# A change to a kernel

A Trainium2 kernel in raw Bass. Each change is traced through the code before it is run; then its result is given, and at the end why.

## The inputs

From the reference program:

~~~python
D_MODEL = 2048
BATCH = 1
SEQ = 256
DEPTH = 1
CHUNK = 64
Q_BLOCK = 128
MIX_WIDTH = D_MODEL
EPS = 1e-6
MLA_HEADS = 8
MLA_Q_LORA = 512
MLA_KV_LORA = 256
MLA_NOPE = 128
MLA_ROPE = 64
MLA_V = 128
ROPE_BASE = 10000.0
SB_HEADS = 8
SB_DIM = 64
FOX_HEADS = 8
FOX_DIM = 64
IN_SIZES = (MLA_Q_LORA, MLA_KV_LORA, MLA_ROPE, 3 * SB_HEADS * SB_DIM, 3 * FOX_HEADS * FOX_DIM, FOX_HEADS)
IN_WIDTH = MLA_Q_LORA + MLA_KV_LORA + MLA_ROPE + 3 * SB_HEADS * SB_DIM + 3 * FOX_HEADS * FOX_DIM + FOX_HEADS
OUT_SIZES = (MLA_HEADS * MLA_V, SB_HEADS * SB_DIM, FOX_HEADS * FOX_DIM)
D_FF = 4 * D_MODEL
kernel_name = 'hybrid_mla_stickbreak_fox_block'
_drawn_inputs = setup_inputs
def setup_inputs(seed: int = 0) -> dict:
    key = jax.random.key(seed)
    ks = jax.random.split(key, 20)
    n = jax.random.normal
    f32 = jnp.float32
    L, D = DEPTH, D_MODEL
    return {
        'x': n(ks[0], (BATCH, SEQ, D), f32),
        'c': n(ks[1], (BATCH, D), f32),
        'w_ada': n(ks[2], (L, D, 6 * D), f32) * (0.5 * D ** -0.5),
        'b_ada': n(ks[3], (L, 6 * D), f32) * 0.01,
        'norm_mix': 1.0 + 0.02 * n(ks[4], (L, D), f32),
        'w_in': n(ks[5], (L, D, IN_WIDTH), f32) * D ** -0.5,
        'q_norm': 1.0 + 0.02 * n(ks[6], (L, MLA_Q_LORA), f32),
        'w_uq': n(ks[7], (L, MLA_Q_LORA, MLA_HEADS * (MLA_NOPE + MLA_ROPE)), f32) * MLA_Q_LORA ** -0.5,
        'kv_norm': 1.0 + 0.02 * n(ks[8], (L, MLA_KV_LORA), f32),
        'w_ukv': n(ks[9], (L, MLA_KV_LORA, MLA_HEADS * (MLA_NOPE + MLA_V)), f32) * MLA_KV_LORA ** -0.5,
        'b_forget': 0.1 * n(ks[10], (L, FOX_HEADS), f32),
        'out_norm': 1.0 + 0.02 * n(ks[11], (L, MIX_WIDTH), f32),
        'w_out': n(ks[12], (L, MIX_WIDTH, D), f32) * MIX_WIDTH ** -0.5,
        'norm_ffn': 1.0 + 0.02 * n(ks[13], (L, D), f32),
        'w_ff1': n(ks[14], (L, D, D_FF), f32) * D ** -0.5,
        'w_ff2': n(ks[15], (L, D_FF, D), f32) * D_FF ** -0.5,
        'final_norm': 1.0 + 0.02 * n(ks[16], (D,), f32),
    }
def setup_inputs(seed=0):
    import zlib
    import numpy as np
    out = dict(_drawn_inputs(seed))
    spreads = {}
    factors = {'b_ada': 2.997,
     'norm_mix': 8.0,
     'q_norm': 8.0,
     'kv_norm': 8.0,
     'b_forget': 8.0,
     'out_norm': 21.845,
     'norm_ffn': 16.76,
     'final_norm': 24.563}
    for name, (base, spread) in spreads.items():
        noise = np.random.default_rng([zlib.crc32(name.encode()), seed]).standard_normal(out[name].shape)
        drawn = base * np.exp(spread * noise) if base else spread * noise
        out[name] = __import__('jax').numpy.asarray(drawn.astype(out[name].dtype))
    for name, factor in factors.items():
        out[name] = (out[name] * factor).astype(out[name].dtype)
    return out
~~~

## The kernel

This version passes the check below. Parts that the changes do not touch are left out, as marked.

~~~python
from contextlib import ExitStack
import numpy as np
import concourse.bass as bass
from concourse import mybir
P = 128
D, S, FF = 2048, 256, 8192
EPS = 1e-6
KT = D // P
H, QL, KVL, NOPE, ROPE, VD = 8, 512, 256, 128, 64, 128
DH = 64
CHUNK, ROPE_BASE = 64, 10000.0
MASKED = -1e30
BW = 512
UK = 2
UC = UK * BW
RING = 4
LAG = RING
# ... lines 18 to 22 left out
U_OUT = (D // BW) * (KT // UK)
# ... lines 24 to 27 left out
B_OUT = B_LAT + U_LAT
B_FF = B_OUT + U_OUT
# ... lines 30 to 32 left out
SH_A, SC_A, G_A, SH_M, SC_M, G_M = range(6)
PARTS = (1, 1, 2, 2, 2)
# ... lines 35 to 37 left out
A_GA, A_SHM, A_SCM, A_GM, A_END = 64, 96, 128, 160, 192
# ... lines 39 to 52 left out
        m, half = ada_part(a), 0 if A_GA + A_EARLY <= a < A_OUT else 1
        return (G_A, SH_M, SC_M)[m // KT], m % KT, half
    pair, side, half = a // 4, a % 2, a % 4 // 2
# ... lines 56 to 71 left out
def uses_of(slot_of, count):
    last, rounds, before, number = {}, {}, [], []
    for n in range(count):
        slot = slot_of(n)
        before.append(last.get(slot, -1))
        last[slot] = n
# ... lines 78 to 84 left out
             (64, 67, 70, 73, 75, 78, 80, 83, 86))
USE_XS = 0
USE_IN = 1
USE_LST = 37
USE_OUT = 42
USE_FFN = 46
# ... lines 91 to 99 stand in the diff
ALU, ACT, AX = mybir.AluOpType, mybir.ActivationFunctionType, mybir.AxisListType
SOFT, HEADS = 2 * H, 3 * H
AT_SB, AT_FX, AT_ML = 0, H, 2 * H
LAT_OF = ((0, 1), (2, 3), (4, 5), (6,), (7,), (8,), (9,))
TURN_LAG, WEIGH_LAG = 2, 3
STEPS = H + SOFT + WEIGH_LAG
# ... lines 106 to 114 left out
def ada_out(j):
    at = lambda i: A_OUT + 5 + (A_GM - A_OUT - 5) * min(26, max(0, i - 3)) // 26
    return range(at(j), at(j + 1))
T_CQ, T_CKV, T_KR, T_F = 0, 4, 6, 7
def hybrid_block(nc, xt_in, cols_in, consts_in, w_ada, weights, out):
    ctx = ExitStack()
    with ctx:
        def sb(name, shape, dt=F32, at=ctx):
            return at.enter_context(nc.sbuf_tensor(name, shape, dt))
        def sem(name):
            return ctx.enter_context(nc.semaphore(name))
        raw = sb("raw", [P, RING, UK, BW])
        w_hi = sb("w_hi", [P, RING, UK, BW], F32R)
        w_lo = sb("w_lo", [P, RING, UK, BW], F32R)
# ... lines 129 to 133 left out
        cols = sb("cols", [P, C_END])
# ... lines 135 to 140 left out
        rstd = sb("rstd", [P, 2, S])
# ... lines 142 to 154 left out
        hT = sb("hT", [P, KT, 2, S], F32R)
# ... lines 156 to 182 left out
        y0 = el[:, :, 0:S]
# ... lines 184 to 191 left out
        ps = [ctx.enter_context(nc.psum_tensor(f"ps{i}", [P, 4, 512], F32)) for i in range(2)]
        ld_cols, ld_const, ld_out = sem("ld_cols"), sem("ld_const"), sem("ld_out")
        ld_x = [sem(f"ld_x{i}") for i in range(4)]
        raw_full = [sem(f"raw_full{i}") for i in range(max(RING, RAWS))]
        ada_full = [sem(f"ada_full{i}") for i in range(WIDE)]
        hi_done = sem("hi_done")
        lo_pool, lo_vec = sem("lo_pool"), sem("lo_vec")
        unit_used = sem("unit_used")
        psum_ready = sem("psum_ready")
# ... lines 201 to 214 left out
        mean_done, root_done, rstd_ready = sem("mean_done"), sem("root_done"), sem("rstd_ready")
        t_ready = sem("t_ready")
        op_hi, op_lo = sem("op_hi"), sem("op_lo")
# ... lines 218 to 228 left out
        newton, first_newton = sem("newton"), sem("first_newton")
        warm_ready = sem("warm_ready")
        ln_step = sem("ln_step")
# ... lines 232 to 243 left out
        result_vec, result_pool = sem("result_vec"), sem("result_pool")
        first_t, first_hi, first_lo = sem("first_t"), sem("first_hi"), sem("first_lo")
        block = ctx.enter_context(nc.Block())
        def split(use):
            if USE_OUT <= use < USE_FFN:
                return (ps[0][:, 2:4, :], ps[1][:, 0:2, :])[(use - USE_OUT) % 2]
            return ps[use % 2][:, 0:2, :]
        def quarters(banks):
            return banks.rearrange("p b (h t) -> p (b h) t", h=2)
# ... lines 253 to 257 left out
        def lo_ready(u):
            return (lo_pool, u + 1) if u < B_VEC else (lo_vec, u - B_VEC + 1)
# ... lines 260 to 306 left out
        def result_tiles(k):
            return (tmp, tmp2, sq, ssq)[k // 4][:, k % 4:k % 4 + 2, :]
# ... lines 309 to 311 left out
        def _(sp):
            def load_unit(u):
                if RAW_BEFORE[u] >= 0:
                    sp.wait_ge(*lo_ready(RAW_BEFORE[u]))
                if U_LATE <= u < U_LATE_END and raw_slot(u) >= RING:
                    sp.wait_ge(unit_used, B_OUT)
                sp.dma_start(raw_room(u).rearrange("p k n -> p (k n)"),
                             weights[u, :, :]).then_inc(raw_full[raw_slot(u)], 16)
            def load_ada(a):
                if ADA_BEFORE[a] >= 0:
                    sp.wait_ge(ada_done, ADA_BEFORE[a] + 1)
                if a == A_LATE:
                    sp.wait_ge(unit_used, B_OUT)
                sp.dma_start(ada_room(a), w_ada[a, :, :]).then_inc(ada_full[ada_slot(a)], 16)
            sp.dma_start(cols[:, :], cols_in).then_inc(ld_cols, 16)
# ... lines 327 to 339 left out
            for j in range(UNITS - B_FF - AHEAD):
                load_unit(B_FF + AHEAD + j)
                if j % 2 == 1 and A_GM + j // 2 + ADA < A_END:
                    load_ada(A_GM + j // 2 + ADA)
            def store(k, result, count):
                sp.wait_ge(result, count)
# ... lines 346 to 357 stand in the diff
        def _(sc):
            def hi(u0, step, it, j):
                slot = (u0 + j) % RING
                sc.wait_ge(raw_full[raw_slot(u0 + j)], 16 * RAW_ROUND[u0 + j] + (16 * step // RING) * it)
                if u0 + j >= RING:
                    sc.wait_ge(unit_used, u0 + j - RING + 1 + step * it)
                sc.activation(w_hi[:, slot, :, :], raw_room(u0 + j), ACT.Copy).then_inc(hi_done, 1)
            def square(blocks, it, blk, added):
                sc.wait_ge(x_new, 4 * blocks + 8 * it)
                if added:
                    sc.wait_ge(ssq_done, added)
                sc.activation(sq[:, :, :], xT[:, blk:blk + 4, :], ACT.Square).then_inc(sq_done, 1)
            def square_tiles(blocks, added):
                sc.wait_ge(ssq_done, added)
# ... lines 372 to 380 stand in the diff
                sc.wait_ge(mean_done, 2)
                sc.activation(lat_y, lat_r, ACT.Ln).then_inc(ln_step, 1)
                sc.wait_ge(ln_step, 2)
                sc.activation(lat_y, lat_y, ACT.Exp, scale=-0.5).then_inc(root_done, 1)
                sc.wait_ge(root_done, 2)
                sc.activation(lat_t, lat_y, ACT.Square)
                sc.activation(lat_neg, lat_y, ACT.Copy, scale=-0.5)
                sc.activation(lat_pos, lat_y, ACT.Copy, scale=1.5).then_inc(lat_step, 1)
                sc.wait_ge(lat_step, 1)
                for c in range(4):
                    ins = sc.activation(lat_t[:, c:c + 1], lat_t[:, c:c + 1], ACT.Copy, scale=lat_r[:, c:c + 1])
                ins.then_inc(lat_step, 1)
                sc.wait_ge(lat_step, 2)
                for c in range(4):
                    ins = sc.activation(lat_r[:, c:c + 1], lat_t[:, c:c + 1], ACT.Identity,
                                        bias=lat_pos[:, c:c + 1], scale=lat_neg[:, c:c + 1])
                ins.then_inc(lat_rooted, 1)
            def lat_operand(m):
                sc.wait_ge(part_done, 8 * len(PARTS) - 8 + (1 if m < 2 else 2))
                sc.wait_ge(op_lo, R_CQ + m - 1)
                t = tmp[:, 2 * (m % 2):2 * (m % 2) + 2, :]
                for k in range(2):
                    ins = sc.activation(t[:, k, :], pT[:, T_CQ + 2 * m + k, :], ACT.Copy,
                                        scale=cols[:, C_QN + 2 * m + k:C_QN + 2 * m + k + 1])
                ins.then_inc(t_done, 1)
                sc.wait_ge(t_done, R_CQ + m + 1)
                sc.activation(lat[:, 2 * m:2 * m + 2, 0, :], t, ACT.Copy).then_inc(op_hi, 1)
            def mix_operand(j):
                sc.wait_ge(gain_ready, j + 1)
                sc.wait_ge(*((xn_first, j + 1) if j < 2 else (xn_rest, j // 2)))
                if j >= 2:
                    sc.wait_ge(op_lo, j - 1)
                else:
                    sc.wait_ge(psum_ready, READY_XS)
                for k in range(2):
                    ins = sc.activation(tmp[:, 2 * (j % 2) + k, :], xn[:, 2 * j + k, :], ACT.Identity,
                                        bias=mod[:, SH_A, 2 * j + k:2 * j + k + 1],
                                        scale=gain[:, 2 * j + k:2 * j + k + 1])
                ins.then_inc(t_done, 1)
                sc.wait_ge(t_done, j + 1)
                sc.activation(hT[:, 2 * j:2 * j + 2, 0, :], tmp[:, 2 * (j % 2):2 * (j % 2) + 2, :],
                              ACT.Copy).then_inc(op_hi, 1)
            def operand_hi(n, dst, bias):
                sc.wait_ge(t_ready, scaled(n) + 1)
                t = tmp[:, 2 * (n % 2):2 * (n % 2) + 2, :]
                if bias is None:
                    sc.activation(dst[:, :, 0, :], t, ACT.Copy).then_inc(op_hi, 1)
                else:
                    sc.activation(dst[:, 0, 0, :], t[:, 0, :], ACT.Identity, bias=bias[:, 0:1])
                    sc.activation(dst[:, 1, 0, :], t[:, 1, :], ACT.Identity, bias=bias[:, 1:2]).then_inc(op_hi, 1)
            sc.preload_act_table_set("natural_log_exp_and_others")
            sc.wait_ge(ld_cols, 16)
            sc.activation(c_act[:, :], cols[:, C_C:C_C + KT], ACT.Exp, scale=-1.0).then_inc(silu_step, 1)
# ... lines 434 to 440 stand in the diff
            u = RING
            for p, n in enumerate(PARTS):
                for b in range(BLOCKS):
                    if p + 1 < len(PARTS):
                        if b == (7 if p else 6):
                            mix_operand(PART_AT[p + 2] - 1)
                        if b == 4 and PARTS[p + 1] == 2:
                            mix_operand(PART_AT[p + 1])
                    for _ in range(n):
                        hi(0, 0, 0, u)
                        u += 1
                    if p == 0:
                        sc.wait_ge(unit_used, b + 1)
# ... lines 454 to 462 left out
                    elif b == 3:
# ... lines 464 to 466 left out
                        sc.activation(fl, fl, ACT.Exp, scale=-1.0).then_inc(forget_step, 1)
                        sc.wait_ge(forget_step, 3)
                        sc.activation(fl, fl, ACT.Ln, bias=cols[0:H, C_ONE:C_ONE + 1]).then_inc(forget_step, 1)
# ... lines 470 to 475 left out
                    elif b == 6:
                        sc.wait_ge(part_done, 8 * p + 3)
                        sc.activation(qk[:, 0:4, :], qk[:, 0:4, :], ACT.Copy, scale=DH ** -0.5).then_inc(q_scaled, 1)
                    elif b == 7:
                        sc.wait_ge(part_done, 8 * p + 6)
                        sc.activation(odd[DH:P, 0, :, :], qk[DH:P, 8:12, :], ACT.Copy, scale=DH ** -0.5)
                        sc.activation(qk[0:DH, 8:12, :], qk[0:DH, 8:12, :], ACT.Copy,
                                      scale=DH ** -0.5).then_inc(q_scaled, 1)
            def read_values(n):
                sc.wait_ge(unit_used, B_LAT + LAT_OF[5 + n][-1] + 1)
                for t in range(2):
                    ins = sc.activation(v_mla[:, t, n * BW:(n + 1) * BW], latents[:, t, :], ACT.Copy,
                                        scale=kv_r[:, t:t + 1])
                ins.then_inc(latent_read, 1)
            def soft_parts(i):
# ... lines 491 to 496 left out
                sc.activation(e, e, ACT.Exp, scale=-1.0).then_inc(exp_done, 1)
                sc.wait_ge(exp_done, i + 1)
                sc.activation(e, e, ACT.Ln, bias=cols[:, C_ONE:C_ONE + 1]).then_inc(ln_done, 1)
# ... lines 500 to 506 left out
            def soft_probs(j):
# ... lines 508 to 511 left out
                if j == 0:
                    sc.wait_ge(psum_ready, READY_ROT)
# ... lines 514 to 530 left out
            def head_rough(n, at, count):
                sc.wait_ge(head_step, (1, 5, 9)[n])
                sc.activation(hy[:, :, at:at + count], hss[:, :, at:at + count], ACT.Ln).then_inc(head_ln, 1)
                sc.wait_ge(head_ln, 2 * n + 1)
                sc.activation(hy[:, :, at:at + count], hy[:, :, at:at + count], ACT.Exp, scale=-0.5).then_inc(head_ln, 1)
            def out_hi(pair):
                sc.wait_ge(out_turned, pair + 1)
                for k in range(2):
                    kt = (2 * pair + k + 8) % KT
                    dst = oT[:, kt - 8, 0, :] if pair < 4 else hT[:, kt, 0, :]
                    ins = sc.activation(dst, late_bank(pair)[:, k * S:(k + 1) * S], ACT.Copy,
                                        scale=cols[:, C_OUT + kt:C_OUT + kt + 1])
                ins.then_inc(op_hi, 1)
# ... lines 544 to 546 left out
            for t in range(STEPS):
# ... lines 548 to 556 left out
                if t == 3:
                    sc.wait_ge(forget_step, 6)
                    sc.activation(foxG[32:32 + H, :], foxA[0:H, :], ACT.Copy, scale=-1.0).then_inc(neg_f_ready, 1)
# ... lines 560 to 597 left out
            hi(B_OUT + LAG, 0, 0, 2)
            head_rough(2, AT_ML, H)
            sc.wait_ge(c_kept, 2)
            sc.wait_ge(op_lo, R_O + 4)
            sc.activation(crep_ps[1], c_rep[:, D // 2:D], ACT.Copy).then_inc(c_back, 1)
# ... lines 603 to 605 left out
            hi(B_OUT + LAG, 0, 0, 3)
            out_hi(4)
            out_hi(5)
            hi(B_OUT + LAG, 0, 0, 4)
            out_hi(6)
            out_hi(7)
            for j in range(5, U_OUT - 2):
                hi(B_OUT + LAG, 0, 0, j)
                if j in (13, 17, 25):
                    b = (13, 17, 25).index(j)
# ... lines 616 to 622 stand in the diff
                    sc.wait_ge(ada_done, A_GM)
                if j == 0:
                    for k in range(2):
                        sc.wait_ge((first_t, t_ready)[k], 1)
                        sc.activation(hT[:, k, 0, :], tmp[:, 2 * (R_FFN % 2) + k, :], ACT.Identity,
# ... lines 628 to 641 stand in the diff
                        sc.activation(tmp[:, :, :], set_of(use1 + b + 2 * it), ACT.Relu).then_inc(relu_done, 1)
                        sc.wait_ge(relu2, 8 * half + b + 1 + 2 * it)
                        sc.activation(act[:, 4 * b + 8 * it:4 * b + 8 * it + 4, 0, :], tmp2[:, :, :],
                                      ACT.Copy).then_inc(act_hi, 1)
                def down(it, last=False):
                    for b in range(2):
                        for j in range(16):
                            if not (last and b == 1 and j >= 16 - LAG):
                                hi(base + U_FF1 + LAG, 32, it, 16 * b + j)
                        if last and b == 1:
                            square_tiles(12, 6)
                        elif half == 1:
                            square(8 + b + 1, it, 4 * b + 8 * it, 3 + b + 2 * it)
                            sc.wait_ge(sq_done, 13 + b + 2 * it + 1)
                            for k in range(4 * b + 8 * it, 4 * b + 8 * it + 4):
                                ins = sc.activation(xT[:, k, :], xT[:, k, :], ACT.Copy,
                                                    scale=cols[:, C_FIN + k:C_FIN + k + 1])
                            ins.then_inc(x_scaled, 1)
                if half == 0:
                    for it in range(2):
                        down(it)
# ... lines 663 to 669 stand in the diff
                gp.wait_ge(sq_done, n)
                gp.tensor_tensor(ssq[:, :, :], ssq[:, :, :], sq[:, :, :], ALU.add).then_inc(ssq_done, 1)
            def lo(u):
                slot = u % RING
                gp.wait_ge(hi_done, u + 1)
                gp.tensor_tensor(w_lo[:, slot, :, :], raw_room(u),
                                 w_hi[:, slot, :, :].bitcast(F32), ALU.subtract).then_inc(lo_pool, 1)
            def lat_lo(m):
                gp.wait_ge(op_hi, R_CQ + m + 1)
                gp.tensor_tensor(lat[:, 2 * m:2 * m + 2, 1, :], tmp[:, 2 * (m % 2):2 * (m % 2) + 2, :],
                                 lat[:, 2 * m:2 * m + 2, 0, :].bitcast(F32), ALU.subtract).then_inc(op_lo, 1)
            gp.memset(pT[:, 0, :], 1.0).then_inc(warm_ready, 1)
            y, t, r = y0[:, 0, :], tmp2[:, 0, :], rstd[:, 0, :]
# ... lines 683 to 688 stand in the diff
            gp.wait_ge(first_newton, 3)
            gp.tensor_tensor(r, t, y, ALU.mult).then_inc(rstd_ready, 1)
            gp.wait_ge(rstd_ready, 1)
            for k in range(2):
                gp.tensor_tensor(xn[:, 2 * k:2 * k + 2, :], xT[:, 2 * k:2 * k + 2, :],
                                 rstd[:, 0, :].unsqueeze(1).to_broadcast([P, 2, S]), ALU.mult).then_inc(xn_first, 1)
            def mix_lo(j):
                gp.wait_ge(op_hi, j + 1)
                gp.wait_ge(op_lo, j)
                gp.tensor_tensor(hT[:, 2 * j:2 * j + 2, 1, :], tmp[:, 2 * (j % 2):2 * (j % 2) + 2, :],
                                 hT[:, 2 * j:2 * j + 2, 0, :].bitcast(F32), ALU.subtract).then_inc(op_lo, 1)
            for u in range(U_IN + 4):
                if u in MIX_POOL:
                    mix_lo(MIX_POOL[u])
                lo(u)
# ... lines 704 to 710 left out
            gp.wait_ge(unit_used, U_IN)
# ... lines 712 to 763 left out
            for k in (6, 8, 10):
                gp.tensor_tensor(result_tiles(k), xT[:, k:k + 2, :],
                                 rstd[:, 0, :].unsqueeze(1).to_broadcast([P, 2, S]), ALU.mult).then_inc(result_pool, 1)
        @block.vector
        def _(ve):
            def lo(u):
                slot = u % RING
                ve.wait_ge(hi_done, u + 1)
                ve.tensor_tensor(w_lo[:, slot, :, :], raw_room(u),
                                 w_hi[:, slot, :, :].bitcast(F32), ALU.subtract).then_inc(lo_vec, 1)
            def ada_tile(a):
                room = ada_room(a)
                g, kt, half = ada_of(a)
                if A_GA <= a < A_GM:
                    m = ada_part(a)
                    second = a >= A_OUT or A_X <= a < A_X + A_EARLY
                    part, c = part_sum[:, m:m + 1], crep_ps[half]
                else:
                    second = half == 1
                    part, c = half_sum[:, a % 2:a % 2 + 1], crep_ps[half] if a < A_GA else c_rep[:, half * D // 2:(half + 1) * D // 2]
                bias = cols[:, C_B + KT * g + kt:C_B + KT * g + kt + 1] if g not in (SC_A, SC_M) else \
                    plus_one[:, kt:kt + 1] if g == SC_A else plus_one[:, KT + kt:KT + kt + 1]
                ve.wait_ge(ada_full[ada_slot(a)], 16 * ADA_ROUND[a])
                if a >= 2:
                    ve.wait_ge(ada_done, a - 1)
                ve.tensor_tensor_reduce(out=room, in0=room, scale=1.0,
                                        scalar=part if second else bias, in1=c, op0=ALU.mult, op1=ALU.add,
                                        accum_out=mod[:, g, kt:kt + 1] if second else part
                                        ).then_inc(ada_done, 1)
            def mean(use, bank, half, width):
                return ve.tensor_scalar(rstd[:, half, :], ps[use % 2][:, bank, 0:S], 1.0 / width, EPS,
                                        ALU.mult, ALU.add)
            def invert(n):
                y, t, r = y0[:, 0, :], tmp2[:, 0, :], rstd[:, 0, :]
                ve.wait_ge(root_done, n)
# ... lines 799 to 804 stand in the diff
                                        op1=ALU.mult).then_inc(rstd_ready, 1)
                ve.wait_ge(rstd_ready, n)
            def make_gain(g, c, k0, n, last):
                ve.wait_ge(ada_done, last + 1)
                ve.tensor_tensor(gain[:, k0:k0 + n], mod[:, g, k0:k0 + n], cols[:, c + k0:c + k0 + n],
                                 ALU.mult).then_inc(gain_ready, 1)
            def slot_of(n):
                return tmp[:, 2 * (n % 2):2 * (n % 2) + 2, :]
            def scaled_pair(n, src, g, half):
                if n >= 2:
                    ve.wait_ge(op_lo, n - 1)
                for k in range(2):
                    ins = ve.scalar_tensor_tensor(out=slot_of(n)[:, k, :], in0=src[:, k, :], scalar=g[:, k:k + 1],
                                                  in1=rstd[:, half, :], op0=ALU.mult, op1=ALU.mult)
                ins.then_inc(t_ready, 1)
            def operand_lo(n, dst, bias):
                ve.wait_ge(op_hi, n + 1)
                if bias is None:
                    ve.tensor_tensor(dst[:, :, 1, :], slot_of(n), dst[:, :, 0, :].bitcast(F32),
                                     ALU.subtract).then_inc(op_lo, 1)
                else:
# ... lines 826 to 829 left out
                    ins.then_inc(op_lo, 1)
# ... lines 831 to 834 left out
            def add_block(p, b):
                use, dst = in_use(p, b), part_dest(b)
# ... lines 837 to 839 left out
                ve.wait_ge(unit_used, 8 * PART_AT[p] + PARTS[p] * (b + 1))
                ve.tensor_tensor(dst, dst, part_psum(b, use), ALU.add).then_inc(part_done, 1)
                ve.wait_ge(part_done, 8 * p + b + 1)
                ve.sem_inc(psum_free, 1)
            def gate_block(use, used, step, blocks, blk, g, it):
                ve.wait_ge(unit_used, used + step * it)
# ... lines 846 to 849 left out
                ve.wait_ge(x_new, 4 * blocks + 4 + 8 * it)
# ... lines 851 to 862 left out
            ve.tensor_tensor(c_act[:, :], cols[:, C_C:C_C + KT], den, ALU.mult).then_inc(silu_step, 1)
# ... lines 864 to 870 left out
            def mix_lo(j):
                ve.wait_ge(op_hi, j + 1)
                if j - 1 in MIX_POOL.values():
                    ve.wait_ge(op_lo, j)
                ve.tensor_tensor(hT[:, 2 * j:2 * j + 2, 1, :], tmp[:, 2 * (j % 2):2 * (j % 2) + 2, :],
                                 hT[:, 2 * j:2 * j + 2, 0, :].bitcast(F32), ALU.subtract).then_inc(op_lo, 1)
            def latent_means():
                banks = split(USE_LST)
                ve.wait_ge(lat_summed, 2)
                for k, n_feat in enumerate((QL, KVL)):
                    ins = ve.tensor_scalar(lat_r[:, 2 * k:2 * k + 2], banks[:, 0, 2 * k:2 * k + 2], 1.0 / n_feat, EPS,
                                           ALU.mult, ALU.add)
                ins.then_inc(mean_done, 1)
# ... lines 884 to 886 left out
                ve.tensor_tensor(sp[:, 1, 0:S], banks[:, 1, 0:S], consts[:, K_SIN:K_SIN + S],
                                 ALU.mult).then_inc(kr_term, 1)
                ve.wait_ge(kr_term, 2)
                ve.sem_inc(psum_free, 1)
                ve.tensor_tensor(pT[:, T_KR, :], sp[:, 0, 0:S], sp[:, 1, 0:S], ALU.add).then_inc(rope_done, 1)
            ve.wait_ge(c_spread, 1)
            for a in range(2):
                ada_tile(a)
# ... lines 895 to 901 stand in the diff
            for a in range(4, 8):
                ada_tile(a)
            mix_gain(0)
            mix_lo(0)
            ve.wait_ge(rstd_ready, 1)
            for p, n in enumerate(PARTS):
                last = p + 1 == len(PARTS)
                for b in range(BLOCKS):
                    todo = list(ada_in_part(p, b))
                    if not last:
# ... lines 912 to 917 left out
                    for a in todo[:1]:
                        ada_tile(a)
                    if p == 2 and b >= 6:
                        h = b - 6
                        ve.tensor_copy(c_rep[:, h * D // 2:(h + 1) * D // 2], crep_ps[h]).then_inc(c_kept, 1)
# ... lines 923 to 938 left out
            def read_latent(n):
                ve.wait_ge(unit_used, B_LAT + LAT_OF[n][-1] + 1)
                if n == 2:
                    ve.wait_ge(op_lo, R_CQ + 3)
# ... lines 943 to 946 left out
                else:
                    ve.tensor_tensor(dests[n], quarters(latents), r, ALU.mult).then_inc(latent_read, 1)
# ... lines 949 to 959 left out
            def read_group(n):
                ready, src, c, heads = ((4, ps[1][:, 3, :], H * VD, 4), (8, ps[1][:, 3, :], H * VD + 4 * DH, 4),
# ... lines 962 to 965 left out
                ve.wait_ge(out_ready, ready)
# ... lines 967 to 991 left out
            def out_lo(pair):
                ve.wait_ge(op_hi, R_O + pair + 1)
# ... lines 994 to 1000 left out
                ins.then_inc(op_lo, 1)
            for t in range(STEPS):
# ... lines 1003 to 1005 left out
                if t == H:
                    ve.wait_ge(psum_ready, READY_ROT)
                    ve.tensor_tensor(tmp2[:, :, :], quarters(latents), sin4, ALU.mult).then_inc(rope_turned, 1)
# ... lines 1009 to 1022 left out
                ahead = 2 if len(LAT_OF[min(t, 6)]) > 1 else 1
# ... lines 1024 to 1036 left out
                if t == H + 4:
# ... lines 1038 to 1040 left out
                    ve.tensor_scalar(h, h, 1.0 / DH, EPS, ALU.mult, ALU.add).then_inc(head_step, 1)
# ... lines 1042 to 1065 left out
            for a in range(A_OUT, A_OUT + WIDE):
                ada_tile(a)
            out_lo(4)
            out_lo(5)
            out_lo(6)
            out_lo(7)
            def gate_out(b):
# ... lines 1073 to 1085 stand in the diff
            invert(3)
            ve.wait_ge(op_lo, R_FFN - 1)
            for k in range(2):
                ve.scalar_tensor_tensor(out=slot_of(R_FFN)[:, k, :], in0=xT[:, k, :], scalar=gain[:, k:k + 1],
                                        in1=rstd[:, 0, :], op0=ALU.mult, op1=ALU.mult)\
                    .then_inc((first_t, t_ready)[k], 1)
            for k in range(2):
                ve.wait_ge(*((first_hi, 1), (op_hi, R_FFN + 1))[k])
                ve.scalar_tensor_tensor(out=hT[:, k, 1, :], in0=slot_of(R_FFN)[:, k, :], scalar=mod[:, SH_M, k:k + 1],
                                        in1=hT[:, k, 0, :].bitcast(F32), op0=ALU.add, op1=ALU.subtract)\
                    .then_inc((first_lo, op_lo)[k], 1)
            for j in range(1, 9):
                if j < 8:
# ... lines 1099 to 1112 stand in the diff
                            ada_tile(A_GM + 4 * it + j // 2)
                    n = 8 * half + it + 1
                    ve.wait_ge(relu_done, n)
                    if n > 1:
                        ve.wait_ge(act_lo, n - 1)
                    ve.scalar_tensor_tensor(out=tmp2[:, :, :], in0=set_of(use1 + it), scalar=0.0, in1=tmp[:, :, :],
# ... lines 1119 to 1123 left out
                    ve.tensor_tensor(act[:, 4 * it:4 * it + 4, 1, :], tmp2[:, :, :],
                                     act[:, 4 * it:4 * it + 4, 0, :].bitcast(F32), ALU.subtract).then_inc(act_lo, 1)
# ... lines 1126 to 1128 left out
                def down(it, last=False):
                    for b in range(2):
                        for j in range(16):
                            if not (last and b == 1 and j >= 16 - LAG):
                                lo(base + U_FF1 + LAG + 32 * it + 16 * b + j)
                        gate_block(use2 + b + 2 * it, base + U_FF1 + 16 * b + 16, 32, 4 + 4 * half + b,
                                   4 * b + 8 * it, G_M, it)
                if half == 0:
                    for it in range(2):
                        down(it)
# ... lines 1139 to 1145 stand in the diff
            ve.wait_ge(root_copied, 1)
            ve.wait_ge(x_scaled, 3)
            for k in (0, 2, 4):
                ve.tensor_tensor(result_tiles(k), xT[:, k:k + 2, :], root_ps.unsqueeze(1).to_broadcast([P, 2, S]),
                                 ALU.mult).then_inc(result_vec, 1)
            for k in range(KT - 4, KT):
                ve.scalar_tensor_tensor(out=ssq[:, k % 4, :], in0=xT[:, k, :], scalar=cols[:, C_FIN + k:C_FIN + k + 1],
                                        in1=root_ps, op0=ALU.mult, op1=ALU.mult).then_inc(result_vec, 1)
        @block.tensor
        def _(pe):
# ... lines 1156 to 1169 stand in the diff
                            pe.matmul(acc[:, n, :], w, rhs[:, kt0 + k, half, :],
                                      start=first and k == 0 and n % 2 == 0 and half == 0, stop=False,
                                      skip_group_check=True)
                pe.wait_ge(*lo_ready(u))
                for k in range(UK):
                    for n in range(4):
                        ins = pe.matmul(acc[:, n, :], w_lo[:, slot, k, n * P:(n + 1) * P], rhs[:, kt0 + k, 0, :],
                                        start=False, stop=last and k == UK - 1, skip_group_check=True)
                ins.then_inc(unit_used, 1)
            def turned_unit(u, acc, lhs, kt0, ready, first, last):
                slot = u % RING
                pe.wait_ge(*ready)
                pe.wait_ge(hi_done, u + 1)
                for k in range(UK):
                    for t in range(2):
                        for half in range(2):
                            pe.matmul(acc[:, t, :], lhs[:, kt0 + k, half, t * P:(t + 1) * P], w_hi[:, slot, k, :],
                                      start=first and k == 0 and half == 0, stop=False, skip_group_check=True)
                pe.wait_ge(*lo_ready(u))
# ... lines 1189 to 1192 left out
                ins.then_inc(unit_used, 1)
# ... lines 1194 to 1198 left out
            def residual_sums(use, bank, added, squares):
# ... lines 1200 to 1206 left out
                ins.then_inc(psum_ready, 1)
# ... lines 1208 to 1227 left out
            ins.then_inc(psum_ready, 1)
            pe.wait_ge(ada_done, 6)
            keep_warm(5)
            for p, n in enumerate(PARTS):
                for b in range(BLOCKS):
                    product(8 * PART_AT[p] + n * b, n, in_use(p, b), hT, 2 * PART_AT[p],
                            lambda j: (op_lo, PART_AT[p] + j + 1), turned=b in V_BLOCKS)
                    if p + 1 == len(PARTS) and b == 3:
                        take(USE_LST)
                        banks = split(USE_LST)
# ... lines 1238 to 1250 left out
                        pe.matmul(banks[:, 1, 0:S], consts[:, K_ROT:K_ROT + P], pT[:, T_KR, :], start=True,
                                  stop=True, skip_group_check=True).then_inc(kr_turned, 1)
# ... lines 1253 to 1268 left out
            def rotate_queries():
# ... lines 1270 to 1273 left out
                ins.then_inc(psum_ready, 1)
            def stick_scores(i):
# ... lines 1276 to 1287 left out
                pe.matmul(z[:, S:S + P], ident16, mask_sb, start=False, stop=True,
                          skip_group_check=True).then_inc(scores_done, 1)
            def stick_sums(i):
# ... lines 1291 to 1295 left out
                pe.matmul(z[:, S:S + P], triangle, e[:, S:S + P], start=False, stop=True,
                          skip_group_check=True).then_inc(sums_done, 1)
# ... lines 1298 to 1308 left out
            def soft_scores(j):
# ... lines 1310 to 1328 left out
                for q in range(2):
# ... lines 1330 to 1332 left out
                    ins = pe.matmul(s[:, 2 * q * P:(2 * q + 1) * P], ident16, mask, start=False, stop=q == 1,
                                    skip_group_check=True)
# ... lines 1335 to 1340 left out
            def soft_weigh(j):
                g, n, d = out_group(j), j % H, DH if j < H else VD
                v = v_fx if j < H else v_mla
                first = j % (4 if j < H else 2) == 0
# ... lines 1345 to 1350 left out
            def out_turn(pair):
                if pair < 4:
# ... lines 1353 to 1355 left out
                    elif pair:
                        pe.wait_ge(op_lo, R_O + pair)
                else:
                    pe.wait_ge(normed_mla, pair - 3)
                    pe.wait_ge(op_lo, R_O + pair - 1)
# ... lines 1361 to 1406 left out
            take(USE_FFN)
            residual_sums(USE_FFN, 1, 3, 9)
            stay_warm(3)
            pe.wait_ge(rstd_ready, 3)
            stay_warm(3)
            for half in range(2):
                base = B_FF + half * (U_FF1 + U_FF2)
                use1, use2 = ((USE_FF1A, USE_FF2A), (USE_FF1B, USE_FF2B))[half]
# ... lines 1415 to 1423 stand in the diff
                    product(base + U_FF1 + 16 * b, 16, use2 + b, act, 0, lambda j: (act_lo, 8 * half + j // 2 + 1))
            take(USE_END)
            residual_sums(USE_END, 0, 6, 16)
def feature_columns(v):
    return np.asarray(v).reshape(-1, P).T
def shape_constants():
    c = np.zeros((P, K_END), np.float32)
    m = np.arange(P)
# ... lines 1432 to 1434 left out
    inv = np.float32(ROPE_BASE) ** (-np.arange(0, ROPE, 2, dtype=np.float32) / np.float32(ROPE))
    ang = np.arange(S, dtype=np.float32)[None, :] * inv[m % (ROPE // 2)][:, None]
    c[:, K_COS:K_COS + S] = np.cos(ang)
    c[:, K_SIN:K_SIN + S] = np.sin(ang)
    q, k = m[:, None], m[None, :]
    c[:, K_TRI:K_TRI + P] = np.where(q >= k, -1.0, 0.0)
# ... lines 1441 to 1451 left out
def kernel(x, c, w_ada, b_ada, norm_mix, w_in, q_norm, w_uq, kv_norm, w_ukv, b_forget,
# ... lines 1453 to 1464 left out
    parts = [w_in[UK * P * at:UK * P * (at + n)] for at, n in zip(PART_AT, PARTS)]
    parts += [
        uq[:, :, :NOPE].reshape(QL, -1), uq[:, :, NOPE:].reshape(QL, -1),
        ukv[:, :, :NOPE].reshape(KVL, -1), ukv[:, :, NOPE:].reshape(KVL, -1), np.roll(a(w_out)[0], -H * VD, axis=0)]
# ... lines 1469 to 1473 left out
    weights = np.concatenate(parts)
    ada = a(w_ada)[0].T.reshape(6, KT, P, D)
    ada = np.stack([ada[g, kt, :, half * (D // 2):(half + 1) * (D // 2)] for g, kt, half in map(ada_of, range(A_END))])
    cols = np.zeros((P, C_END), f32)
    for at, v in ((C_B, a(b_ada)[0]), (C_MIX, a(norm_mix)[0]), (C_FFN, a(norm_ffn)[0]),
                  (C_OUT, a(out_norm)[0]), (C_FIN, final_norm), (C_QN, a(q_norm)[0]), (C_KVN, a(kv_norm)[0])):
        v = feature_columns(v)
        cols[:, at:at + v.shape[1]] = v
# ... lines 1482 to 1488 stand in the diff
    nc = bacc.Bacc("TRN2", target_bir_lowering=False, num_devices=1)
    aps = [nc.dram_tensor(f"in_{n}", v.shape, F32, kind="ExternalInput").ap() for n, v in arrays.items()]
    y = nc.dram_tensor("y", (P, KT * S), F32, kind="ExternalOutput").ap()
    hybrid_block(nc, *aps, y)
    r = run_bass_kernel_spmd(nc, [{f"in_{n}": v for n, v in arrays.items()}], core_ids=[0])
    got = r.results[0]["y"]
    return np.ascontiguousarray(got.reshape(P, KT, S).transpose(2, 1, 0).reshape(1, S, D))
~~~

## The check

Each version is built for the chip and then run in the instruction-level simulator with its race detector on. The run must end, and the outputs must be finite and agree with the reference within bounds. A version can fail by a data race, a semaphore race, a deadlock, NaN or inf, wrong values, a read of memory that it has not written, or a refusal by the build. The simulator fills memory that was never written with NaN and refuses most reads of bytes that still belong to an earlier tile. The race detector takes semaphore waits and drains, with what follows from them, as order. Queue order serves between TensorE's matmuls and transposes, except in the row-tile case below; on another engine it does not order a compute instruction's write after an earlier compute instruction's read, whatever the distance. It also counts as data races, when nothing orders them, two engines on one PSUM bank and 32-partition quadrant, reads included; two matmuls from different row tiles of one tiling mode into one bank and quadrant; and two Pool instructions in which different Q7 cores both read or both write the same 16 partitions, the cores being counted from each operand's start partition. A wait on an engine's compute instruction covers its earlier compute instructions. Most reads of SBUF or PSUM bytes last written under another tensor's name are refused, padding included.

## Change 1, to the kernel above

~~~diff
--- before.py
+++ after.py
@@ -91,9 +91,9 @@
 USE_FF1A, USE_FF2A, USE_FF1B, USE_FF2B, USE_END = 47, 55, 59, 67, 71
 READY_XS, READY_ROT, READY_FFN, READY_END = 1, 2, 3, 4
 R_MIX, R_CQ, R_CKV, R_O, R_FFN = 0, 8, 10, 11, 19
-C_C, C_B, C_MIX, C_FFN, C_OUT, C_FIN, C_QN, C_KVN, C_BF, C_ONE, C_ID = np.cumsum(
-    [0, D // P, 6 * KT, KT, KT, KT, KT, QL // P, KVL // P, 1, P]).tolist()
-C_END = C_ID + P
+C_C, C_B, C_MIX, C_FFN, C_OUT, C_FIN, C_QN, C_KVN, C_BF, C_ONE, C_ID, C_EPS = np.cumsum(
+    [0, D // P, 6 * KT, KT, KT, KT, KT, QL // P, KVL // P, 1, P, P]).tolist()
+C_END = C_EPS + 1
 K_ROT, K_COS, K_SIN, K_TRI, K_NEG, K_SEL, K_BF = np.cumsum([0, P, S, S, P, P, H]).tolist()
 K_END = K_BF + 4 * P // 2
 F32, F32R, BF16 = mybir.dt.float32, mybir.dt.float32r, mybir.dt.bfloat16
@@ -346,12 +346,9 @@
                 sp.dma_start(out[:, k * S:(k + 2) * S],
                              result_tiles(k).rearrange("p a b -> p (a b)")).then_inc(ld_out, 16)
             store(0, result_vec, 1)
-            store(6, result_pool, 1)
             store(2, result_vec, 2)
             store(4, result_vec, 3)
-            store(8, result_pool, 2)
             store(12, result_vec, 5)
-            store(10, result_pool, 3)
             store(14, result_vec, 7)
             sp.wait_ge(ld_out, 128)
         @block.scalar
@@ -372,9 +369,10 @@
                 for n in range(4):
                     sc.wait_ge(x_new, 4 * blocks - 3 + n)
                     sc.activation(sq[:, n, :], xT[:, KT - 4 + n, :], ACT.Square).then_inc(sq_done, 1)
-            def rough(n):
-                sc.wait_ge(mean_done, n)
-                sc.activation(y0[:, 0, :], rstd[:, 0, :], ACT.Ln).then_inc(ln_step, 1)
+            def rough(n, use, bank, ready):
+                sc.wait_ge(psum_ready, ready)
+                sc.activation(y0[:, 0, :], ps[use % 2][:, bank, 0:S], ACT.Ln, scale=1.0 / D,
+                              bias=cols[:, C_EPS:C_EPS + 1]).then_inc(ln_step, 1)
                 sc.wait_ge(ln_step, n)
                 sc.activation(y0[:, 0, :], y0[:, 0, :], ACT.Exp, scale=-0.5).then_inc(root_done, 1)
             def root_latents():
@@ -434,7 +432,7 @@
             for b in range(4):
                 sc.wait_ge(ld_x[b], 16)
                 sc.activation(squares[b][:, :, :], xT[:, 4 * b:4 * b + 4, :], ACT.Square).then_inc(sq_done, 1)
-            rough(1)
+            rough(1, USE_XS, 0, READY_XS)
             mix_operand(0)
             for u in range(RING):
                 hi(0, 0, 0, u)
@@ -616,7 +614,7 @@
                     square(b + 1, 0, 4 * b, b)
             square_tiles(4, 3)
             hi(B_OUT + LAG, 0, 0, U_OUT - 2)
-            rough(3)
+            rough(3, USE_FFN, 1, READY_FFN)
             hi(B_OUT + LAG, 0, 0, U_OUT - 1)
             for j in range(8):
                 if j == 0:
@@ -628,14 +626,14 @@
                                       bias=mod[:, SH_M, k:k + 1]).then_inc((first_hi, op_hi)[k], 1)
                     continue
                 operand_hi(R_FFN + j, hT[:, 2 * j:2 * j + 2, :, :], mod[:, SH_M, 2 * j:2 * j + 2])
-                if j >= 6:
-                    hi(B_FF + LAG, 0, 0, j - 6)
+                if j >= 3:
+                    hi(B_FF + LAG, 0, 0, j - 3)
             for half in range(2):
                 base = B_FF + half * (U_FF1 + U_FF2)
                 use1 = (USE_FF1A, USE_FF1B)[half]
                 for it in range(4):
                     for b in range(2):
-                        for j in range(2 if half == it == b == 0 else 0, 8):
+                        for j in range(5 if half == it == b == 0 else 0, 8):
                             hi(base + LAG, 16, it, 8 * b + j)
                         sc.wait_ge(unit_used, base + 8 * b + 8 + 16 * it)
                         sc.wait_ge(squared, 8 * half + b + 2 * it)
@@ -663,7 +661,11 @@
                 else:
                     down(0)
                     down(1, last=True)
-            rough(4)
+            rough(4, USE_END, 0, READY_END)
+            for n, k in enumerate((6, 8, 10)):
+                sc.wait_ge(result_pool, n + 1)
+                sc.dma_start(out[:, k * S:(k + 2) * S],
+                             result_tiles(k).rearrange("p a b -> p (a b)")).then_inc(ld_out, 16)
         @block.gpsimd
         def _(gp):
             def add_squares(n):
@@ -683,6 +685,7 @@
             gp.wait_ge(root_done, 1)
             gp.tensor_tensor(t, y, y, ALU.mult).then_inc(first_newton, 1)
             gp.wait_ge(first_newton, 1)
+            gp.wait_ge(mean_done, 1)
             gp.tensor_tensor(t, t, r, ALU.mult).then_inc(first_newton, 1)
             gp.wait_ge(first_newton, 2)
             gp.tensor_scalar(t, t, -0.5, 1.5, ALU.mult, ALU.add).then_inc(first_newton, 1)
@@ -799,6 +802,7 @@
                 ve.scalar_tensor_tensor(out=t, in0=y, scalar=-0.5, in1=y, op0=ALU.mult,
                                         op1=ALU.mult).then_inc(newton, 1)
                 ve.wait_ge(newton, 2 * n - 5)
+                ve.wait_ge(mean_done, n)
                 ve.tensor_tensor(t, t, r, ALU.mult).then_inc(newton, 1)
                 ve.wait_ge(newton, 2 * n - 4)
                 ve.scalar_tensor_tensor(out=r, in0=t, scalar=1.5, in1=y, op0=ALU.add,
@@ -895,7 +899,7 @@
             ve.wait_ge(c_spread, 2)
             ada_tile(2)
             ada_tile(3)
-            ve.wait_ge(psum_ready, READY_XS)
+            ve.wait_ge(ln_step, 1)
             mean(USE_XS, 0, 0, D).then_inc(mean_done, 1)
             ve.wait_ge(mean_done, 1)
             ve.sem_inc(psum_free, 1)
@@ -1073,13 +1077,15 @@
                 gate_block(USE_OUT + b, B_OUT + OUT_ENDS[b], 0, b, 4 * b, G_A, 0)
             for j in range(U_OUT):
                 for a in ada_out(j):
-                    ada_tile(a)
+                    if a + 1 < A_GM:
+                        ada_tile(a)
                 if j in (12, 16, 24):
                     gate_out((12, 16, 24).index(j))
+            gate_out(3)
+            ada_tile(A_GM - 1)
             make_gain(SC_M, C_FFN, 0, KT, A_GM - 1)
-            gate_out(3)
             ve.wait_ge(gain_ready, 9)
-            ve.wait_ge(psum_ready, READY_FFN)
+            ve.wait_ge(ln_step, 3)
             mean(USE_FFN, 1, 0, D).then_inc(mean_done, 1)
             ve.wait_ge(mean_done, 3)
             ve.sem_inc(psum_free, 1)
@@ -1099,14 +1105,15 @@
                     norm_t(R_FFN, j)
                 if j > 1:
                     norm_lo(R_FFN, SH_M, j - 1)
-                if j in (3, 4):
-                    lo(B_FF + j - 1)
+                if j in (3, 4, 5, 7, 8):
+                    lo(B_FF + (3, 4, 5, 7, 8).index(j) + 2)
             for half in range(2):
                 base = B_FF + half * (U_FF1 + U_FF2)
                 use1 = (USE_FF1A, USE_FF1B)[half]
                 for it in range(8):
                     for j in range(8):
-                        lo(base + LAG + 8 * it + j)
+                        if not (half == it == 0 and j < 3):
+                            lo(base + LAG + 8 * it + j)
                         if half == 0 and j == 1 and it == 0:
                             ve.wait_ge(c_kept, 2)
                         if half == 0 and j % 2 == 1:
@@ -1139,7 +1146,7 @@
                 else:
                     down(0)
                     down(1, last=True)
-            ve.wait_ge(psum_ready, READY_END)
+            ve.wait_ge(ln_step, 4)
             mean(USE_END, 0, 0, D).then_inc(mean_done, 1)
             invert(4)
             ve.tensor_copy(root_ps, rstd[:, 0, :]).then_inc(root_copied, 1)
@@ -1156,14 +1163,31 @@
             def take(use):
                 if use >= 1:
                     pe.wait_ge(psum_free, use)
-            def unit(u, banks, rhs, kt0, ready, first, last, ahead=None):
+            def first_unit(u, banks):
+                acc = quarters(banks)
+                pe.wait_ge(hi_done, u + 1)
+                for k in range(UK):
+                    pe.wait_ge(*((first_hi, 1), (op_hi, R_FFN + 1))[k])
+                    for n in range(4):
+                        pe.matmul(acc[:, n, :], w_hi[:, u % RING, k, n * P:(n + 1) * P], hT[:, k, 0, :],
+                                  start=k == 0 and n % 2 == 0, stop=False, skip_group_check=True)
+                pe.wait_ge(*lo_ready(u))
+                for k in range(UK):
+                    for n in range(4):
+                        pe.matmul(acc[:, n, :], w_lo[:, u % RING, k, n * P:(n + 1) * P], hT[:, k, 0, :],
+                                  start=False, stop=False, skip_group_check=True)
+                for k in range(UK):
+                    pe.wait_ge(*((first_lo, 1), (op_lo, R_FFN + 1))[k])
+                    for n in range(4):
+                        ins = pe.matmul(acc[:, n, :], w_hi[:, u % RING, k, n * P:(n + 1) * P], hT[:, k, 1, :],
+                                        start=False, stop=False, skip_group_check=True)
+                ins.then_inc(unit_used, 1)
+            def unit(u, banks, rhs, kt0, ready, first, last):
                 slot = u % RING
                 acc = quarters(banks)
-                pe.wait_ge(*(ahead or ready))
+                pe.wait_ge(*ready)
                 pe.wait_ge(hi_done, u + 1)
                 for k in range(UK):
-                    if k and ahead:
-                        pe.wait_ge(*ready)
                     for n in range(4):
                         w = w_hi[:, slot, k, n * P:(n + 1) * P]
                         for half in range(2):
@@ -1415,9 +1439,9 @@
                 for b in range(8):
                     if half == b == 0:
                         take(use1)
-                        for j in range(8):
-                            unit(base + j, split(use1), hT, UK * j, (op_lo, R_FFN + j + 1), j == 0, j == 7,
-                                 (first_lo, 1) if j == 0 else None)
+                        first_unit(base, split(use1))
+                        for j in range(1, 8):
+                            unit(base + j, split(use1), hT, UK * j, (op_lo, R_FFN + j + 1), False, j == 7)
                         continue
                     product(base + 8 * b, 8, use1 + b, hT, 0, lambda j: (op_lo, R_FFN + j + 1))
                 for b in range(4):
@@ -1482,7 +1506,8 @@
     cols[:, C_C:C_C + D // P] = feature_columns(a(c)[0])
     cols[:H, C_BF] = a(b_forget)[0]
     cols[:, C_ONE:C_ONE + P] = 1.0
-    cols[:, C_ID:] = np.eye(P, dtype=f32)
+    cols[:, C_ID:C_EPS] = np.eye(P, dtype=f32)
+    cols[:, C_EPS] = EPS
     xt = a(x)[0].reshape(S, KT, P).transpose(2, 1, 0).reshape(P, -1)
     arrays = {"xt": xt, "cols": cols, "consts": shape_constants(), "ada": ada, "weights": weights}
     arrays = {n: np.ascontiguousarray(v) for n, v in arrays.items()}
~~~

### Trace

1. Inventory, in diff order.
   - Column constants: `C_EPS` added, `C_END = C_EPS + 1`.
   - SP: stores 6, 8 and 10 removed.
   - ACT `rough`: reads PSUM directly, with scale 1/D and bias `C_EPS`, gated on `psum_ready` instead of `mean_done`. Its first call becomes `rough(1, USE_XS, 0, READY_XS)`.
   - ACT `rough(3, USE_FFN, 1, READY_FFN)`.
   - ACT: `hi` of B_FF+4..+8 moves among operands 3..7; the main loop starts at 5.
   - ACT: `rough(4, ...)`, then three stores incrementing `ld_out`.
   - Pool and `invert`: added waits on `mean_done`.
   - DVE: the three means wait on `ln_step` 1, 3, 4. Tile `A_GM - 1` moves after `gate_out(3)`. `lo` of B_FF+4..+6 moves into the operand loop.
   - PE: new `first_unit`; `unit` loses `ahead`; the call site changes.
   - Host: the identity slice is bounded and the EPS column filled.

2. Columns. There are twelve names and twelve cumsum entries: C_C 0, C_B 16, C_MIX 112, C_FFN 128, C_OUT 144, C_FIN 160, C_QN 176, C_KVN 180, C_BF 182, C_ONE 183, C_ID 311, C_EPS 439, C_END 440. The identity fill `C_ID:C_EPS` is 128 wide. SBUF growth is 4 bytes per partition. `cols[:, C_EPS:C_EPS + 1]` arrives with the `cols` load, and ACT has passed `sc.wait_ge(ld_cols, 16)` before `rough(1)`. The hidden uses of the identity cannot be checked for an open-ended slice.

3. Is the ACT operand legal and the value right? ACT may read fp32 PSUM, and ACTIVATE computes func(scale*in + bias), so this is Ln(sum/2048 + 1e-6), the same argument that `rstd` held. The Exp with -0.5 follows `ln_step` n. Counts: `rough(1)` makes 1, the latent Ln makes 2, `rough(3)` 3, `rough(4)` 4. `root_done` runs the same way.

4. Do ACT and DVE now read one PSUM bank together? The Trainium skill's PSUM page makes read against read a collision. ACT reads ps[0] bank 0, ps[0] bank 1 and ps[1] bank 0 (uses 0, 46, 71). DVE reads each bank only after `ve.wait_ge(ln_step, 1)`, 3 and 4, which the Ln itself increments on completion. Those reads are serial. PE gets the bank back through `psum_free`, which DVE raises after waiting for `mean_done`; this is after both reads.

5. Another bank: can DVE read `crep_ps` during the FFN Ln? Tile 159 now runs after `gate_out(3)`, possibly beside `rough(3)`. It has half 1, so it reads `crep_ps[1]`. The definition is left out. The uses during the parts occupy banks 0:2 of both tensors while `crep_ps` is live, and USE_OUT takes ps[0] 2:4 and ps[1] 0:2 while `crep_ps[1]` is live. That leaves ps[1] 2:4, away from ps[0] bank 1. The warm matmuls' bank is hidden; DVE already read the sums beside them.

6. Does y0 have a late reader or writer, now that ACT no longer waits for DVE's mean? For n=3, ACT has passed `square_tiles(4, 3)`, whose last wait is for `x_new` 16, before `rough(3)`, so DVE has finished `gate_out(3)` and everything before it. For n=4, `take(USE_END)` needs 71 frees. For n=1 the sums follow the squares that they read. DVE's own y0 reads in `invert(3)` precede the frees counted for n=4.

7. `rstd` before Newton. Pool: `gp.wait_ge(mean_done, 1)` stands before `t*t*r`. DVE: `ve.wait_ge(mean_done, n)` stands before `t, t, r`. With n=4, `mean_done` counts XS 1, latents 2, FFN 3, END 4, and the newton waits are 3 and 4. The same-engine read-after-write has its semaphore. The mean overwrites `rstd` after `ln_step`, which implies `psum_ready`, hence after the previous users.

8. Tile 159. `ada_out`: at(29) = A_GM, so tile 159 used to fall in j=28; the guard `a + 1 < A_GM` drops just that one. It is then issued after `gate_out(3)`, needing `ada_done` 158, which tiles 0..157 give. `make_gain` waits for 160. Could SP block on tile 159 ahead of an output unit that `gate_out(3)` needs? The last loop starts at load_unit(B_FF + AHEAD), and load_ada(159 + ADA) lies in hidden lines. Only a load below B_FF placed after it would close a cycle; nothing printed shows one. ACT before `rough(3)` needs `x_new` from gate 3 but not tile 159: its wait on `ada_done` A_GM follows.

9. Interleaving of the first FFN units. ACT: op1, op2, op3, hi+4, op4, hi+5, op5, hi+6, op6, hi+7, op7, hi+8. DVE: t1; t2, lo-op1; t3, lo-op2, lo+2; t4, lo-op3, lo+3; t5, lo-op4, lo+4; t6, lo-op5; t7, lo-op6, lo+5; lo-op7, lo+6.
   - hi+4 needs unit_used B_FF+1: `first_unit`, operand 0 and Pool's lo.
   - hi+5 needs unit +1: operand 1.
   - hi+6 needs unit +2: lo+2, done at DVE j=3.
   - hi+7 needs unit +3: lo+3 and operand 3.
   - hi+8 needs unit +4: lo+4 at j=5 and operand 4.
   DVE's lo-op4 needs op4, after hi+4; lo+5 needs hi+5; lo+6 needs hi+6. No cycle among the three engines. Coverage: DVE does +2..+6, then skips j<3 (+4..+6) and resumes at +7. ACT does +4..+8, then resumes at j=5, which is +9. Each is done once, in order.

10. Raw loads behind these. SP's load_ada(A_GM + ADA) follows load_unit(B_FF+AHEAD+1) and, if its room was tile A_GM's, waits for that tile, which DVE now reaches only after lo+6. With AHEAD of 4, unit +6 would be stuck behind it. AHEAD is hidden. The steady loop pairs load_unit(B_FF+AHEAD+j) with the tile run after lo(B_FF+4+j); a four-slot raw ring with load +8+j waiting for lo +4+j fits AHEAD = 8, giving units to +9 before the wait. No printed line shows the smaller value, so this stays a residual risk.

11. `first_unit`. `take(use1)` needs 47, raised by `gate_out(3)`. k=0 waits for `first_hi`, k=1 for `op_hi` 20, which the k=1 activation raises. Start is at n=0 and n=2, one per bank; n=1 and n=3 find cleared bits and overwrite. Then w_lo times hi, then w_hi times lo after `first_lo` and `op_lo` 20. That is the same three products. `unit_used` rises once. Units 1..7 pass first=False and the last stops.

12. Stores. SP has five: 0, 2, 4, 12, 14. ACT has three: 6, 8, 10, on `result_pool` 1, 2, 3, matching Pool's order. The total is 8*16 = 128, the full sum that `sp.wait_ge(ld_out, 128)` requires. ACT issue of a DMA is HWDGE and no cast occurs.

13. Weighing. Nothing printed fails. The riskiest new access is ACT's PSUM read in `rough` beside DVE's mean, closed by `ve.wait_ge(ln_step, ...)`. What remains is the hidden AHEAD and load order, which would give a deadlock. The forecast is a pass.

Verdict before the run: it passes the check (chance of passing: 80 in 100).

### Result

The version passed the check.

## Why change 1 passed

A near version failed with a data race:

~~~text
RaceCondition: Single-core race (core 0)
READ(rstd) without proper synchronization with prior op WRITE(rstd) which is DVE instruction #14, but this READ is only synchronized with DVE instructions through #5.
Prior Instruction I-3191 : DVE TensorScalarPtr wait:S[ln_step]>=1 out=[dt.float32@rstd_set:[[512, 128], [1, 256]]] in=[dt.float32@ps0_set:[[2048, 128], [1, 256]], 0.00048828125, 0.000001] op0=AluOpType.mult reverse0=False op1=AluOpType.add reverse1=False apply_transpose=False is_tensor_scalar_addr=False is_scalar_tensor_tensor=False is_tensor_tensor_scan=False negate_second_output=False  update:S[mean_done]++1
[cut]
~~~

From that version to this one:

~~~diff
--- before.py
+++ after.py
@@ -686,4 +686,5 @@
             gp.tensor_tensor(t, y, y, ALU.mult).then_inc(first_newton, 1)
             gp.wait_ge(first_newton, 1)
+            gp.wait_ge(mean_done, 1)
             gp.tensor_tensor(t, t, r, ALU.mult).then_inc(first_newton, 1)
             gp.wait_ge(first_newton, 2)
@@ -802,4 +803,5 @@
                                         op1=ALU.mult).then_inc(newton, 1)
                 ve.wait_ge(newton, 2 * n - 5)
+                ve.wait_ge(mean_done, n)
                 ve.tensor_tensor(t, t, r, ALU.mult).then_inc(newton, 1)
                 ve.wait_ge(newton, 2 * n - 4)
~~~

The easiest place to break was `rstd`. Before the change, ACT's `rough` waited for `mean_done`, so `root_done` implied that DVE had written `rstd`. Now `rough` reads PSUM itself, and DVE's mean waits for `ln_step`, which the Ln raises. The Exp that raises `root_done` may therefore finish before the mean does. Pool's `gp.wait_ge(root_done, 1)` no longer covers the write of `rstd`.

`gp.wait_ge(mean_done, 1)` before `gp.tensor_tensor(t, t, r, ALU.mult)` restores that order; in `invert` the `newton` wait just before `ve.wait_ge(mean_done, n)` already covered DVE's mean.

The near version lacks both lines. Its message names the write as the DVE instruction that waits `S[ln_step]>=1` and updates `S[mean_done]`, and a READ of `rstd` synchronized only through DVE #5, while the write is #14. The reader's instruction is cut off; it is likely Pool's multiply by `r`, the first reader of that mean. The rule comes from the message and the stated check: off TensorE, a read must be ordered after the write by semaphore waits or drains, with what follows from them.

The `invert` wait stands between a DVE write and a DVE read that the `newton` wait before it already orders. The Trainium skill's VectorE page says the pipeline drain does not make that safe without a semaphore. No run shows that wait missing alone.

On a chip. No chip run of this version is shown, and a pass in the simulator leaves that open.

The trace in hindsight. The forecast was right. Step 7 decided it: it quotes both added waits and places them before the first use of `rstd`, though it does not spell out that `root_done` stopped implying `mean_done`. Step 9's "DVE's lo-op4 needs op4, after hi+4" is right: `operand_hi` comes before `hi(B_FF + LAG, 0, 0, j - 3)` within each j, so op4 follows hi+4, issued at j=3, and precedes hi+5. Steps 2, 5, 8 and 10 rested on left-out lines, step 10 on a guess of AHEAD = 8. The pass settles, for the simulator, the deadlock doubts of steps 8 and 10 and the bank doubt of step 5.

To carry over. When an engine's wait is moved from a producer's semaphore to an earlier one, list every later reader that had relied on that wait for another buffer, and check that each is still ordered after that buffer's writer, by its own wait or through a chain of others.
